# A change to a kernel

A Trainium2 kernel in raw Bass. Each change is traced through the code before it is run; then its result is given, and at the end why.

## The inputs

From the reference program:

~~~python
D_MODEL = 1024
BATCH = 1
SEQ = 1024
DEPTH = 1
ML_H = 4
ML_HD = D_MODEL // 8
ML_W = ML_H * ML_HD
ML_CONV = 4
ML_CHUNK = 64
ATT_H = 8
ATT_KV = 2
ATT_HD = 64
ATT_W = ATT_H * ATT_HD
WINDOW = 128
ATT_BLOCK = WINDOW
ROPE_THETA = 10000.0
MIX_W = ML_W + ATT_W
IN_COLS = 4 * ML_W + 2 * ML_H + ATT_W + 2 * ATT_KV * ATT_HD
D_FF = 2816
FFN_CONV = 3
N_MOD = 6
RMS_EPS = 1e-6
HEAD_DIM = 64
N_Q_HEADS = 8
N_KV_HEADS = 2
Q_PER_KV = N_Q_HEADS // N_KV_HEADS
ATTN_WIDTH = N_Q_HEADS * HEAD_DIM
KV_WIDTH = N_KV_HEADS * HEAD_DIM
ROPE_PAIRS = HEAD_DIM // 4
Q_BLOCK = 128
POOL_WINDOWS = (2, 4, 8, 16)
N_POOL_GROUPS = len(POOL_WINDOWS)
POOL_WIDTH = D_MODEL - ATTN_WIDTH
POOL_GROUP_DIM = POOL_WIDTH // N_POOL_GROUPS
MIX_WIDTH = ATTN_WIDTH + POOL_WIDTH
IN_WIDTH = ATTN_WIDTH + 2 * KV_WIDTH + POOL_WIDTH
D_FF_2 = ((8 * D_MODEL // 3 + 255) // 256) * 256
GRID_W = 64
EPS = 1e-6
_drawn_inputs = setup_inputs
def setup_inputs(seed=0):
    out = dict(first_inputs(seed))
    for name, value in second_inputs(seed + 1).items():
        if name != "x":
            out[name + "_2"] = value
    return out
def setup_inputs(seed=0):
    import zlib
    import numpy as np
    out = dict(_drawn_inputs(seed))
    spreads = {}
    factors = {'pre_mix_g': 3.751,
     'ml_conv_b': 8.0,
     'ml_i_b': 200.0,
     'ml_norm_g': 7.46,
     'attn_sinks': 8.0,
     'attn_norm_g': 4.042,
     'post_mix_g': 3.787,
     'pre_ffn_g': 2.773,
     'ffn_conv_b': 6.994,
     'post_ffn_g': 3.962,
     'norm1_g_2': 2.774,
     'q_norm_g_2': 8.0,
     'k_norm_g_2': 8.0,
     'pool_b_2': 6.442,
     'pool_scale_2': 3.127,
     'norm2_g_2': 7.709}
    for name, (base, spread) in spreads.items():
        noise = np.random.default_rng([zlib.crc32(name.encode()), seed]).standard_normal(out[name].shape)
        drawn = base * np.exp(spread * noise) if base else spread * noise
        out[name] = __import__('jax').numpy.asarray(drawn.astype(out[name].dtype))
    for name, factor in factors.items():
        out[name] = (out[name] * factor).astype(out[name].dtype)
    return out
~~~

## The kernel

This version passes the check below. Parts that the changes do not touch are left out, as marked.

~~~python
import math
from contextlib import ExitStack
import concourse.bass as bass
from concourse import mybir
F32 = mybir.dt.float32
F32R = mybir.dt.float32r
ALU = mybir.AluOpType
ACT = mybir.ActivationFunctionType
AX = mybir.AxisListType
P = 128
D = 1024
T = 1024
DK = D // P
NB = T // P
# ... lines 15 to 17 left out
ML_H = 4
ML_W = ML_H * P
GATE_COL = 4 * ML_W
# ... lines 21 to 27 left out
N_IN = 22
# ... lines 29 to 48 left out
class At:
    def __init__(self, off, i=None, per=0):
        self.off, self.i, self.per = off, i, per
    def __add__(self, k):
        return At(self.off + k, self.i, self.per)
    def val(self, mul=1, add=0):
        return self.off * mul + add if self.i is None else self.i * (self.per * mul) + (self.off * mul + add)
    def half(self, mul=1, add=0):
        return At(self.off // 2, self.i, self.per // 2).val(mul, add)
# ... lines 58 to 69 left out
        self.eng, self.sem, self.n, self.box = eng, sem, start[0], start
# ... lines 71 to 74 left out
    def wait(self, back=0):
# ... lines 76 to 80 left out
def block_kernel(nc, a, out):
    ctx = ExitStack()
    with ctx:
# ... lines 84 to 86 left out
        def sem(name):
            if name not in sems:
                sems[name] = cleared.pop() if cleared else ctx.enter_context(nc.semaphore(name))
            return sems[name]
# ... lines 91 to 115 left out
        with nc.sbuf_tensor("chunk_work", [P, DK * T], F32) as chunk_work:
            pass
        hhi = sb("hhi", [P, DK, T], F32R)
# ... lines 119 to 121 left out
        cbuf = sb("cbuf", [P, 4, T])
# ... lines 123 to 143 left out
        spill = nc.dram_tensor("spill", (P, 6, T), F32, kind="Internal").ap()
        q_parts = nc.dram_tensor("query_parts", (P, NB, 4, 2, P), F32, kind="Internal").ap()
        loaded = [sem("weights_loaded0"), sem("weights_loaded1")]
        hi_done, lo_done = sem("weights_hi"), sem("weights_lo")
        used = sem("tiles_multiplied")
        up_free = sem("up_free")
# ... lines 150 to 152 left out
        def load(sp, w, src):
# ... lines 154 to 158 left out
            sp.dma_start(dst, src).then_inc(loaded[w.off % RAW], 16)
        def split_hi(act, w):
            act.wait_ge(loaded[w.off % RAW], w.half(16, 16))
            act.wait_ge(used, w.val(add=1))
            nc.scalar.activation(whi[:, w.off % RING, :], raw[:, w.off % RAW, :], ACT.Copy).then_inc(hi_done, 1)
# ... lines 164 to 167 left out
        def split_hi_half(act, w, part, gate, n, done):
# ... lines 169 to 172 left out
            else:
                act.wait_ge(used, w.val(add=1))
# ... lines 175 to 185 left out
        def multiplied(eng, w):
            eng.wait_ge(used, w.val(add=1 + RING))
        def columns(w_dram, j, skip=0):
            return w_dram[0].rearrange("(k p) c -> p k c", p=P)[:, :, bass.ds(j.val(P, skip), P)]
        def ff_source(w, base, wg, wv, v0, wd):
# ... lines 191 to 199 left out
            if kind < 4:
                j = At(pair + kind // 2, w.i, per)
                return columns(wg, j) if kind % 2 == 0 else columns(wv, j, v0)
            return wd[0][bass.ds(At(pair + kind - 4, w.i, per).val(P), P), :]
        def tile_source(w):
# ... lines 205 to 211 stand in the diff
                return ff_source(w, T_FF, a["w_up"], a["w_up"], FF, a["w_down"])
            if o < T_OUT2:
                r = o - T_IN2
                return columns(a["w_in_2"], w + ((4 if r < 2 else 5 if r < 5 else -5 if r < 9 else -3) - T_IN2))
            if o < T_FF2:
                return columns(a["w_out_2"], w + (-T_OUT2))
            return ff_source(w, T_FF2, a["w_gate_2"], a["w_up_2"], 0, a["w_down_2"])
        def product(pe, acc, w):
# ... lines 220 to 229 left out
            mm.then_inc(used, 1)
        def half(h):
            return slice(h * HALF, (h + 1) * HALF)
        def product_by_tiles(pe, acc, w, between, passed=None):
            s = w.off % RING
            pe.wait_ge(lo_done, w.val(add=1 + RAW))
            for k in range(DK):
# ... lines 237 to 244 left out
                if k == DK - 1:
                    mm.then_inc(used, 1)
                elif passed:
                    mm.then_inc(passed, 1)
        def product_half(acc, w, h, ks=range(DK)):
# ... lines 250 to 268 left out
        def pair_products(pe, w, op_lo, u0, after_two=None):
            for t in range(2):
                pe.wait_ge(up_free, u0 + t + 1)
# ... lines 272 to 302 left out
        par_turned, par_copied, c_done = sem("params_turned"), sem("params_copied"), sem("c_turned")
# ... lines 304 to 308 left out
        ADA_FIRST = 2
# ... lines 310 to 322 left out
        LN_EXP = "natural_log_exp_and_others"
        def coef_col(c, k):
            return coef[:, 8 * c + k:8 * c + k + 1]
        class Norm:
# ... lines 327 to 337 left out
            def sp(self, sp):
                if self.park:
                    if self.y is not None:
                        sp.wait_ge(self.x_sum, DK)
                    sp.dma_start(x_park, self.src).then_inc(self.parked, 16)
# ... lines 343 to 346 left out
            def act(self, act):
# ... lines 348 to 357 left out
                for k in range(DK):
                    act.wait_ge(self.scaled, last * DK + k + 1)
                    if self.shift is None:
                        ins = nc.scalar.activation(hhi[:, k, :], cbuf[:, k % 2, :], ACT.Copy)
                    else:
                        ins = nc.scalar.activation(hhi[:, k, :], cbuf[:, k % 2, :], ACT.Identity, bias=self.shift(k))
# ... lines 364 to 373 left out
            def dve(self, dve):
                src, y, last = self.src, self.y, self.rounds - 1
# ... lines 376 to 389 left out
                for k in range(DK + 1):
# ... lines 391 to 396 left out
                    if k >= 1:
                        j = k - 1
                        dve.wait_ge(self.op_hi, j + 1)
                        if self.shift is None:
                            ins = nc.vector.tensor_tensor(hlo[:, j, :], cbuf[:, j % 2, :],
                                                          hhi[:, j, :].bitcast(F32), ALU.subtract)
                        else:
                            ins = nc.vector.scalar_tensor_tensor(
# ... lines 405 to 410 left out
        with nc.Block("setup") as block:
            @block.gpsimd
            def _(pool):
# ... lines 414 to 436 left out
            def _(sp):
# ... lines 438 to 458 left out
                for g in range(2):
                    src = a["w_in"][0].rearrange("(k p) c -> p k c", p=P)[:, :, GATE_COL + 4 * g:GATE_COL + 4 * g + 4]
# ... lines 461 to 464 left out
            def _(pe):
# ... lines 466 to 502 left out
            def _(act):
# ... lines 504 to 509 left out
                for name, k in PAR_ROWS:
                    if not name.startswith("pad"):
                        src = srcs[name] if name in srcs else a[name].rearrange("a (j p) -> (a j) p", p=P)
# ... lines 513 to 533 left out
            def _(dve):
# ... lines 535 to 562 left out
        class HalfNorm:
# ... lines 564 to 594 left out
            def columns(self, r, k, h):
                return slice(0, T) if r == 0 and k < self.full else half(h)
# ... lines 597 to 646 left out
            def dve_operands(self, dve, h, ks):
                tok, n0 = half(h), h * DK
                for k in ks:
# ... lines 650 to 657 left out
                    if k >= 1:
                        j = k - 1
                        dve.wait_ge(self.op_hi, n0 + j + 1)
                        if self.shift is None:
                            ins = nc.vector.tensor_tensor(hlo[:, j, tok], cbuf[:, j % 2, tok],
                                                          hhi[:, j, tok].bitcast(F32), ALU.subtract)
                        else:
                            ins = nc.vector.scalar_tensor_tensor(
# ... lines 666 to 668 left out
            def act_operands(self, act, h, ks):
                tok = half(h)
                for k in ks:
                    act.wait_ge(self.scaled, h * DK + k + 1)
                    if self.shift is None:
                        ins = nc.scalar.activation(hhi[:, k, tok], cbuf[:, k % 2, tok], ACT.Copy)
                    else:
                        ins = nc.scalar.activation(hhi[:, k, tok], cbuf[:, k % 2, tok], ACT.Identity, bias=self.shift(k))
                    ins.then_inc(self.op_hi, 1)
            def park(self, sp):
                for h in range(2):
                    sp.wait_ge(self.x_sum, (h + 1) * DK)
                    sp.dma_start(x_park[:, :, half(h)], self.src[:, :, half(h)]).then_inc(self.parked, 16)
            def pe_quad(self, pe, w, early=None):
# ... lines 683 to 687 left out
                for h in range(2):
                    tok = half(h)
                    for k in range(DK):
# ... lines 691 to 695 left out
                        for t in range(2):
# ... lines 697 to 701 left out
                            if h == 1 and k == DK - 1:
                                mm.then_inc(used, 1)
                    for t in (2, 3):
# ... lines 705 to 712 left out
                        if h == 1:
                            mm.then_inc(used, 1)
        qk, vt = ar(0, DK, T), ar(32, ML_H, T)
        hml = qk[:, 0:ML_H, :]
# ... lines 717 to 721 left out
        late_rows = (6 - ADA_FIRST) * DK
        LATE_FROM = 8
        row_z, row_i, row_a, row_w, row_m, row_c = (
            arena[0:ML_H, kb * 256:kb * 256 + T] for kb in (32, 36, 40, 44, 60, 64))
        col_space = gateF[:, :, :].rearrange("p a b -> p (a b)")
        cols = col_space[:, 0:P].rearrange("p (a c h) -> p a c h", a=4, h=ML_H)
        decay = col_space[:, P:P + ML_H * NB].rearrange("p (h c) -> p h c", c=NB)
        m0 = small[0:ML_H, 44:52]
        rows_dram = nc.dram_tensor("gate_rows", (ML_H, T), F32, kind="Internal").ap()
        gains_dram = nc.dram_tensor("gain_rows", (ML_H, T), F32, kind="Internal").ap()
        gains_stored = sem("gain_rows_stored")
        KEY_SCALE = math.log(float(P) ** -0.5)
        tap, conv, conv_step = sem("ml_tap"), sem("ml_conv"), sem("ml_conv_step")
        spilled = [sem(f"spilled{i}") for i in range(4)]
        tables_in, raw_copied, rotated, rope_step = (sem("rope1_" + x) for x in ("tables", "copied", "rotated", "steps"))
        query_hi, query_lo = sem("query_hi"), sem("query_lo")
        hi_stored = [sem("query_hi_stored0"), sem("query_hi_stored1")]
# ... lines 739 to 743 left out
        gate_sum, gate_row, rows_stored = sem("gate_sum"), sem("gate_rows"), sem("gate_rows_stored")
        g_dve, g_act, g_pe = sem("gates_vector"), sem("gates_scalar"), sem("gates_turned")
# ... lines 746 to 760 stand in the diff
        def tok(c):
            return slice(c * P, (c + 1) * P)
        def exponents(dve, c):
            dve.wait_ge(rows_in[c // 2], 16)
            nc.vector.tensor_tensor(row_bc[:, :, tok(c)], row_bc[:, :, tok(c)],
                                    causal[:, :].unsqueeze(1).to_broadcast([P, ML_H, P]), ALU.add).then_inc(masked, 1)
        def exponentials(act, c):
            act.wait_ge(masked, c + 1)
            for h in range(ML_H):
                ins = nc.scalar.activation(row_bc[:, h, tok(c)], row_bc[:, h, tok(c)], ACT.Exp, bias=cols[:, 0, c, h:h + 1])
            ins.then_inc(decayed, 1)
        def in_sp(sp):
# ... lines 773 to 775 left out
            for t in range(4, N_IN + 4):
                load(sp, At(t), tile_source(At(t)))
                for n in late_at(t - 2):
                    if n == 0:
                        sp.wait_ge(rope_step, 3 * len(ROPED))
                    if n >= 3:
# ... lines 782 to 788 stand in the diff
                        two = slice(c * P, (c + 2) * P)
                        sp.dma_start(row_bc[:, :, two], rows_dram[:, two].partition_broadcast(P))\
# ... lines 791 to 794 left out
        def in_pe(pe):
# ... lines 796 to 814 left out
            for t in range(2, N_IN):
                pe.wait_ge(up_free, t + 1)
# ... lines 817 to 835 left out
        def in_act(act):
            norm_mix.act(act)
            act.wait_ge(gate_loaded, 32)
            nc.scalar.activation(gateR[:, 0, :, :], gateF[:, :, :], ACT.Copy).then_inc(gate_hi, 1)
            for t in range(2):
                split_hi(act, At(t + AHEAD))
            for t in range(N_IN):
                if t >= 2:
                    split_hi(act, At(t + AHEAD))
                if 4 <= t < 8:
                    n = t - 4
                    act.wait_ge(rope_step, 3 * n + 6)
                    if n >= 2:
# ... lines 849 to 857 stand in the diff
                if kind == "qkv":
                    if t >= 4:
                        act.wait_ge(spilled[t % 4], 16)
                    nc.scalar.activation(c, acc, ACT.Copy).then_inc(up_free, 1)
                    act.wait_ge(up_free, t + 3)
                    act.sem_inc(raw_copied, 1)
                elif kind == "conv":
                    if t < 10:
                        act.wait_ge(spilled[t % 4], 48 if t >= 8 else 32)
                    elif t < 12:
                        act.wait_ge(hi_stored[t % 2], 64)
                        act.wait_ge(query_lo, 4)
                    nc.scalar.activation(c, acc, ACT.Identity, scale=conv_w(t - 6, 3),
                                         bias=par_col("ml_conv_b", t - 6)).then_inc(tap, 1)
# ... lines 872 to 882 stand in the diff
                if t == 1:
                    act.wait_ge(gate_sum, 1)
# ... lines 885 to 888 left out
                if t == 2:
                    act.wait_ge(g_dve, 4)
                    nc.scalar.activation(row_a, row_a, ACT.Exp, scale=-1.0).then_inc(g_act, 1)
                    act.wait_ge(g_act, 1)
                    nc.scalar.activation(row_a, row_a, ACT.Ln, bias=onesF[0:ML_H, 0:1]).then_inc(g_act, 1)
                if t == 5:
                    act.wait_ge(g_dve, 12)
                    nc.scalar.activation(row_w, row_w, ACT.Exp).then_inc(g_act, 1)
                    nc.scalar.activation(row_z, row_z, ACT.Exp).then_inc(g_act, 1)
                    nc.scalar.activation(row_m, row_m, ACT.Exp, scale=-1.0).then_inc(g_act, 1)
        def in_dve(dve):
            n = [0]
            def link(ins):
                ins.then_inc(g_dve, 1)
                n[0] += 1
                dve.wait_ge(g_dve, n[0])
# ... lines 905 to 916 left out
            def gates_first():
                nc.vector.memset(row_c, 1.0).then_inc(g_dve, 1)
                n[0] += 1
                dve.wait_ge(g_dve, n[0])
# ... lines 921 to 946 left out
            for t in range(N_IN):
# ... lines 948 to 957 left out
                if kind_of(t) == "conv":
                    acc, c = up[t % 2], cbuf[:, t % 4, :]
                    dve.wait_ge(tap, t - 5)
                    for d in (1, 2, 3):
                        if d > 1:
                            dve.wait_ge(conv_step, 2 * (t - 6) + d - 1)
                        nc.vector.scalar_tensor_tensor(out=c[:, d:T], in0=acc[:, 0:T - d], scalar=conv_w(t - 6, 3 - d),
                                                       in1=c[:, d:T], op0=ALU.mult, op1=ALU.add)\
                          .then_inc(up_free if d == 3 else conv_step, 1)
                if t == 7:
# ... lines 968 to 970 left out
                    nc.vector.tensor_copy(decay[:, :, :].rearrange("p h c -> p (h c)"),
                                          gates_out[:, P:P + ML_H * NB]).then_inc(g_dve, 1)
# ... lines 973 to 978 left out
                        dve.wait_ge(late_reduced, seg - 1)
                    add_ada_row(late_acc[seg % 2], late_row[m % 3], k).then_inc(late_added, 1)
# ... lines 981 to 988 stand in the diff
                    for c, gain, seg in ((1, "post_mix_g", 2), (2, "pre_ffn_g", 4), (3, "post_ffn_g", 5)):
                        gains(c, gain, seg)
        def in_pool(pool):
            for t in range(2):
# ... lines 993 to 996 left out
                pool.dma_start(spill[:, 4 + t, :], cbuf[:, t, :]).then_inc(spilled[t], 16)
            def query(n):
# ... lines 999 to 1002 left out
                store_query(pool, n, 0, hi.bitcast(F32), hi_stored[n % 2])
                pool.wait_ge(query_lo, n + 1)
                store_query(pool, n, 1, c, spilled[t % 4])
            query(0)
            pool.wait_ge(g_dve, 8)
            pool.dma_start(rows_dram, row_a).then_inc(rows_stored, 16)
            query(1)
            query(2)
# ... lines 1011 to 1019 stand in the diff
        VA = P + 1
        work_at = [0]
        def work(*shape):
            n, at = math.prod(shape), work_at[0]
# ... lines 1024 to 1033 stand in the diff
        THREE = 3 * VA
        ps_main = [up[0][:, i * HALF:i * HALF + THREE].rearrange("p (h b) -> p h b", b=VA) for i in range(2)]
# ... lines 1036 to 1038 left out
        ps_s, ps_t = heads(down[1][:, 0:512]), heads(down[1][:, 512:1024])
# ... lines 1040 to 1045 left out
            sp.dma_start(gain_rows[c % 3], gains_dram[:, c * P:(c + 1) * P].partition_broadcast(P)).then_inc(gains_in[c % 3], 16)
        qa = ar(16, 4, T)
# ... lines 1048 to 1077 stand in the diff
                if c >= 3:
                    pool.wait_ge(c_main, c - 1)
                nc.gpsimd.tensor_tensor(gained[c % 2], qk[:, 0:ML_H, tok(c)], gain_rows[c % 3], ALU.mult).then_inc(c_gained, 1)
            def values(c):
                pool.wait_ge(c_tokens, c + 1)
                if c >= 2:
                    pool.wait_ge(c_update, c - 1)
                nc.gpsimd.tensor_tensor(value_w[c % 2], value_tok[c % 2],
# ... lines 1086 to 1093 stand in the diff
            multiplied(pool, At(N_IN - 1))
            nc.gpsimd.memset(value_tok[0][:, :, P:VA], 1.0)
# ... lines 1096 to 1103 left out
            keys.pool_zeros(pool)
# ... lines 1105 to 1111 left out
        def chunk_act(act, keys):
            def tokens(c):
# ... lines 1114 to 1117 left out
                if c < NB - 1:
                    nc.scalar.activation(key_tok[c % 2], ps_k, ACT.Copy)
# ... lines 1120 to 1128 stand in the diff
                v = stats[c % 2][1]
                act.wait_ge(c_sq, c + 1)
# ... lines 1131 to 1138 stand in the diff
            for c in range(NB):
                if c + 2 < NB:
# ... lines 1141 to 1154 stand in the diff
                mm.then_inc(c_turned, 1)
            def update(c):
# ... lines 1157 to 1161 left out
                for h in range(ML_H):
                    mm = nc.tensor.matmul(update_of(h), key_tok[c % 2][:, h, :], value_w[c % 2][:, h, :],
                                          start=True, stop=True)
                mm.then_inc(c_update, 1)
            def outputs(c):
                pe.wait_ge(c_weights, c + 1)
# ... lines 1168 to 1175 left out
                for h in range(ML_H):
                    mm = nc.tensor.matmul(main_of(c, h), weights_[c % 2][:, h, :], value_tok[c % 2][:, h, :],
# ... lines 1178 to 1182 left out
            def turn_back(c):
                pe.wait_ge(c_scaled, c + 1)
                if c:
                    pe.wait_ge(c_done, c)
                for h in range(ML_H):
                    mm = nc.tensor.transpose(ps_t[:, h, :], scaled[c % 2][:, h, :], identF[:, :])
                mm.then_inc(c_out, 1)
# ... lines 1190 to 1196 stand in the diff
            update(0)
            for c in range(NB):
# ... lines 1199 to 1205 left out
            pe.wait_ge(kv_in[1], 16)
            keys.pe(pe)
            turn_back(NB - 2)
            return lambda: turn_back(NB - 1)
        def chunk_dve(dve, keys):
            def weigh(c):
# ... lines 1212 to 1215 left out
                nc.vector.tensor_tensor(weights_[c % 2], row_bc[:, :, tok(c)], ps_s, ALU.mult).then_inc(c_weights, 1)
# ... lines 1217 to 1219 left out
            def new_state(c):
                old, new = state[c % 2], state[(c + 1) % 2]
                dve.wait_ge(c_update, c + 1)
                if c == 0:
                    nc.vector.tensor_copy(new[:, 0:3, :], ps_update)
                    ins = nc.vector.tensor_copy(new[:, 3, :], ps_last_update)
                else:
                    dve.wait_ge(c_state, c)
                    for h in range(ML_H):
                        ins = nc.vector.scalar_tensor_tensor(out=new[:, h, :], in0=old[:, h, :],
                                                             scalar=decay[:, h, c:c + 1], in1=update_of(h),
                                                             op0=ALU.mult, op1=ALU.add)
                ins.then_inc(c_state, 1)
            def denominators(c):
                r, low = stats[c % 2][0], cols[:, 3, c, :]
                parts = ((slice(0, 3), ps_main[c % 2][:, :, P]), (slice(3, 4), last_head[c % 2][:, P:VA]))
                dve.wait_ge(c_last, c + 1)
                for hs, d in parts:
                    nc.vector.tensor_tensor(r[:, hs], d, low[:, hs], ALU.max).then_inc(c_den, 1)
                for i, (hs, d) in enumerate(parts):
                    dve.wait_ge(c_den, 5 * c + i + 1)
                    nc.vector.scalar_tensor_tensor(out=r[:, hs], in0=d, scalar=-1.0, in1=r[:, hs], op0=ALU.mult,
                                                   op1=ALU.max).then_inc(c_den, 1)
                dve.wait_ge(c_den, 5 * c + 4)
                nc.vector.reciprocal(r, r).then_inc(c_den, 1)
            def scale(c):
                r, v = stats[c % 2]
                dve.wait_ge(c_rstd, c + 1)
                if c >= 2:
                    dve.wait_ge(c_out, c - 1)
                nc.vector.tensor_tensor(v, v, r, ALU.mult).then_inc(c_scaled_by, 1)
                dve.wait_ge(c_scaled_by, c + 1)
                nc.vector.tensor_tensor(scaled[c % 2][:, 0:3, :], ps_main[c % 2][:, :, 0:P],
                                        v[:, 0:3].unsqueeze(2).to_broadcast([P, 3, P]), ALU.mult)
                nc.vector.tensor_scalar(scaled[c % 2][:, 3, :], last_head[c % 2][:, 0:P], v[:, 3:4], None, ALU.mult)\
                  .then_inc(c_scaled, 1)
# ... lines 1256 to 1262 stand in the diff
            weigh(1)
            for c in range(NB):
# ... lines 1265 to 1279 stand in the diff
        cos_t, sin_t = ar(40, T), ar(44, T)
        gflat = gateR[:, :, :, :].rearrange("p i a b -> p (i a b)")
        hflat, lflat = hhi[:, :, :].rearrange("p k t -> p (k t)"), hlo[:, :, :].rearrange("p k t -> p (k t)")
        def attention(name, full, stage, ka, va):
# ... lines 1284 to 1286 left out
            ptile = ML_H * P
# ... lines 1288 to 1312 left out
            S = {x: sem(f"{name}_{x}") for x in names}
            sink_neg, sink_pos = down[1][:, HALF:HALF + 8], down[1][:, HALF + 8:HALF + 16]
            class Keys:
                def act_key(self, act, g, r):
                    nc.scalar.activation(khh[64 * r:64 * r + 64, g, pad:kn], ka[64 * g:64 * g + 64, :],
                                         ACT.Copy).then_inc(S["keys"], 1)
# ... lines 1319 to 1323 left out
                def act_values(self, act):
                    act.wait_ge(S["vturned"], 1)
                    nc.scalar.activation(vall[:, pad // P:, :, 64:128], self.turned(), ACT.Copy).then_inc(S["vhi"], 1)
# ... lines 1327 to 1329 left out
                def pool_key(self, pool, g):
                    pool.wait_ge(S["keys"], 2 * g + 2)
# ... lines 1332 to 1338 left out
                def dve_keys(self, dve, g):
                    dve.wait_ge(S["keys"], 2 * g + 2)
                    nc.vector.tensor_tensor(klo[0:64, g, pad:kn], ka[64 * g:64 * g + 64, :],
                                            khh[64 * g:64 * g + 64, g, pad:kn].bitcast(F32), ALU.subtract).then_inc(S["klo"], 1)
# ... lines 1343 to 1350 left out
            lead = stage(Keys())
            ps_t = down[0]
            ps_o = [down[1][:, 0:512], down[1][:, 512:1024] if full else down[1][:, 0:512]]
            def query_blocks(eng, ahead, body):
                ahead()
                body(At(0), True)
                with eng.Fori(0, 3) as i:
                    body(At(1, i, 2), True)
                    body(At(2, i, 2), True)
                body(At(7), False)
# ... lines 1361 to 1397 left out
            q_in = [[sem(f"{name}_queries{j}_{b}") for b in range(2)] for j in range(parts)]
            first_block = At(0)
            with nc.Block(name) as block:
                @block.sync
                def _(sp):
                    def fetch(n):
                        q = qsts[n.off % 2].rearrange("p j s t -> p (j s t)").bitcast(F32)
                        w = 1024 // parts
                        src = q_parts[:, bass.ds(n.val(), 1), :, :, :].rearrange("p n j s t -> p (n j s t)")
                        ge(sp, S["scores"], unit(n, 0), -per_n)
                        if n.off == 1:
                            sp.wait_ge(S["scores"], 1)
                        for j in range(parts):
                            if full and n.off == 0 and n.i is None:
                                lead.sp_query(sp, j)
                            sp.dma_start(q[:, j * w:(j + 1) * w], src[:, j * w:(j + 1) * w]).then_inc(q_in[j][n.off % 2], 16)
# ... lines 1414 to 1421 stand in the diff
                        n, e = norm(n, e)
                        u, sl = unit(n, e), e % 2
                        act.wait_ge(S["neg_max"], u.val(add=1))
                        ge(act, S["turned"], At(2 * u.off, u.i, 2 * u.per), -2)
                        if full:
                            nc.scalar.activation(prob[sl], up[sl][:, :], ACT.Exp, scale=SC, bias=st[:, sl, 4:5],
                                                 accum_out=st[:, sl, 8:9]).then_inc(S["exp"], 1)
                        else:
                            for r in range(4):
                                nc.scalar.activation(prob[sl][:, r * wk:(r + 1) * wk], up[sl][:, r * wk:(r + 1) * wk],
                                                     ACT.Exp, scale=SC, bias=st[:, sl, 4 + r:5 + r],
# ... lines 1433 to 1435 left out
                    def ahead():
                        lead.act(act)
                        exponentials(At(0), 0)
                    def body(n, more):
                        for e in range(per_n):
# ... lines 1441 to 1447 left out
                            for h in range(2):
                                act.wait_ge(S["turned"], u.val(2, h + 1))
                                nc.scalar.activation(half_of(pths[(e // units) % 2], e, h), half_src(h),
                                                     ACT.Copy).then_inc(S["p_hi"], 1)
# ... lines 1452 to 1460 left out
                    def take_out(n, gr, g):
                        act.wait_ge(S["pv"], gr.val(add=1))
                        for half in range(2):
                            o_ = ps_o[side(gr)][0:64, :].rearrange("p (j s t) -> p j s t", s=2, t=P)[:, :, half, :]
                            ins = nc.scalar.activation(qa[64 * half:64 * half + 64, 2 * g:2 * g + 2, tokens(n)], o_,
                                                       ACT.Copy)
                        ins.then_inc(S["out"], 1)
                    def copy_out(gr):
                        act.wait_ge(S["pv"], gr.val(add=1))
                        ge(act, S["out"], gr)
                        nc.scalar.activation(otmp[0:64, :], ps_o[side(gr)][64:128, :], ACT.Copy).then_inc(S["out_copy"], 1)
                    query_blocks(act, ahead, body)
                @block.gpsimd
                def _(pool):
# ... lines 1475 to 1483 left out
                    def body(n, more):
# ... lines 1485 to 1499 left out
                def _(pe):
                    def scores(n, e, first=False):
# ... lines 1502 to 1514 left out
                        else:
                            mask = 0 if n.off == 0 and n.i is None else 1
                            keys = bass.ds(n.val(P), 2 * P)
# ... lines 1518 to 1529 left out
                    def turn(n, e):
                        u, sl = unit(n, e), e % 2
                        pe.wait_ge(S["scaled"], u.val(add=1))
                        for h in range(2):
                            ge(pe, S["p_lo"], At(2 * u.off + h, u.i, 2 * u.per), -1)
                            for k in range(4):
                                src = prob[sl][:, (4 * h + k) * P:(4 * h + k + 1) * P] if full else \
# ... lines 1537 to 1573 left out
                    def body(n, more):
# ... lines 1575 to 1593 left out
                def _(dve):
# ... lines 1595 to 1628 left out
                    def outputs(n, gr, g):
                        dve.wait_ge(S["out_copy"], gr.val(add=1))
                        for half in range(2):
                            o_ = ps_o[side(gr)][0:64, :].rearrange("p (j s t) -> p j s t", s=2, t=P)[:, :, half, :]
                            t_ = otmp[0:64, :].rearrange("p (j s t) -> p j s t", s=2, t=P)[:, :, half, :]
                            ins = nc.vector.tensor_tensor(qa[64 * half:64 * half + 64, 2 * g:2 * g + 2, tokens(n)],
                                                          o_, t_, ALU.add)
                        ins.then_inc(S["out"], 1)
# ... lines 1637 to 1646 left out
                    def body(n, more):
                        for e in range(per_n):
                            if full and n.off == 0 and n.i is None:
                                lead.dve_unit(dve, e)
# ... lines 1651 to 1660 left out
                    query_blocks(dve, ahead, body)
        lasting = ("weights_loaded0", "weights_loaded1", "weights_hi", "weights_lo", "tiles_multiplied", "up_free",
                   "dve_step", "spilled0", "spilled1", "spilled2", "spilled3", "gate_rows_stored", "gain_rows_stored",
                   "query_hi_stored0", "query_hi_stored1")
        used_up = [n for n in sems if n not in lasting]
# ... lines 1666 to 1674 stand in the diff
                self.keys.act_values(act)
                act.wait_ge(c_done, NB)
                for i in range(2):
                    act.wait_ge(spilled[i], 64)
            def pool(self, pool):
                in_pool(pool)
                chunk_pool(pool, self.keys)
                pool.wait_ge(c_done, NB)
            def pe(self, pe):
                in_pe(pe)
                self.last_turn = chunk_pe(pe, self.keys)
# ... lines 1686 to 1688 left out
            def dve(self, dve):
                in_dve(dve)
                chunk_dve(dve, self.keys)
                dve.wait_ge(c_done, NB)
            def dve_second(self, dve):
                self.keys.dve_values(dve)
        attention("attn", False, FirstLead, cbuf[:, 2, :], cbuf[:, 3, :])
        class Mix:
# ... lines 1697 to 1703 left out
            def act(self, act):
                def hi(j):
                    nc.scalar.activation(hhi[:, j, :], self.tile(j), ACT.Copy).then_inc(self.op_hi, 1)
# ... lines 1707 to 1709 left out
                for j in range(4):
                    nc.scalar.activation(cbuf[:, j, :], self.tile(4 + j), ACT.Square).then_inc(self.squared, 1)
# ... lines 1712 to 1716 left out
                nc.scalar.activation(r, down[1][:, :], ACT.Ln, bias=eps, scale=1.0 / 512).then_inc(self.log_done, 1)
                act.wait_ge(self.log_done, 1)
                nc.scalar.activation(r, r, ACT.Exp, scale=-0.5).then_inc(self.rstd_done, 1)
# ... lines 1720 to 1753 left out
            def sp(self, sp):
                sp.wait_ge(self.lead.op_lo, DK)
                sp.dma_start(xt, x_park).then_inc(self.back, 16)
                for t in range(4, DK + 4):
                    load(sp, At(self.base + t), tile_source(At(self.base + t)))
# ... lines 1759 to 1855 left out
        def feed_forward(name, base, y, conv_gelu, lead, norm, tail=None, next_w=None, finish=None):
# ... lines 1857 to 1903 left out
            def sp_program(sp):
                def fetch(w):
                    load(sp, w, tile_source(w))
# ... lines 1907 to 2289 left out
        class Pooling:
# ... lines 2291 to 2294 left out
            def sp(self, sp):
                sp.dma_start(edge_t, a["edge"]).then_inc(self.loaded, 16)
                sp.dma_start(pool_wt, a["pool_w_2"][0].rearrange("g c d -> c g d")).then_inc(self.loaded, 16)
# ... lines 2298 to 2343 left out
            def act(self, act, g):
                act.wait_ge(self.product_done, g + 1)
                nc.scalar.activation(pool_u[:, g, :], down[g % 2][:, :], ACT.Identity, bias=coef[:, 32 + g:33 + g],
                                     scale=par_col("pool_scale_2", g)).then_inc(self.biased, 1)
# ... lines 2348 to 2364 left out
            def sp(self, sp):
                ffn1.sp(sp)
                sp.wait_ge(used, T_IN2 + RING)
                pooling.sp(sp)
                sp.dma_start(cos_t, a["rope"][:, 2, :]).then_inc(tables, 16)
                sp.dma_start(sin_t, a["rope"][:, 3, :]).then_inc(tables, 16)
                for t in range(4, N_IN2 + 4):
                    load(sp, At(t + T_IN2), tile_source(At(t + T_IN2)))
                    if t >= 11:
                        self.store(sp, t - 11)
# ... lines 2375 to 2671 left out
            def sp(self, sp):
                for b in range(NB):
                    sp.wait_ge(self.copied, b + 1)
                    if b >= NB // 2:
                        sp.wait_ge(self.other, b - NB // 2 + 1)
                    sp.dma_start(out_v[b], rows[:, b, :]).then_inc(self.stored, 16)
                sp.wait_ge(self.stored, 16 * NB)
        ffn2 = feed_forward("ffn2", T_FF2, xt, False, out2, norm2_2, finish=Output())
        with nc.Block("ffn2") as block:
            @block.sync
            def _(sp):
                ffn2.sp(sp)
            @block.tensor
            def _(pe):
                ffn2.pe(pe)
            @block.scalar
            def _(act):
                ffn2.act(act)
            @block.vector
            def _(dve):
                ffn2.dve(dve)
            @block.gpsimd
            def _(pool):
# ... lines 2695 to 2731 left out
~~~

## The check

Each version is built for the chip and then run in the instruction-level simulator with its race detector on. The run must end, and the outputs must be finite and agree with the reference within bounds. A version can fail by a data race, a semaphore race, a deadlock, NaN or inf, wrong values, a read of memory that it has not written, or a refusal by the build. The simulator fills memory that was never written with NaN and refuses most reads of bytes that still belong to an earlier tile.

## Change 1, to the kernel above

~~~diff
--- before.py
+++ after.py
@@ -205,7 +205,8 @@
             o = w.off
             if o < T_OUT:
                 r = o - T_IN
-                return columns(a["w_in"], w + (20 if r < 2 else 14 if r < 6 else -6), 8 if r < 6 else 0)
+                shift = 20 if r < 2 else 14 if r < 6 else -6 if r < 14 else -2 if r < 18 else -10
+                return columns(a["w_in"], w + shift, 8 if r < 6 else 0)
             if o < T_FF:
                 return columns(a["w_out"], w + (-T_OUT))
             if o < T_IN2:
@@ -746,15 +747,16 @@
         gates_out = down[1]
         ROPED = (0, 2, 3, 4, 5)
         def kind_of(t):
-            return "qkv" if t < 6 else "conv" if t < 14 else "v" if t < 18 else "o"
+            return "qkv" if t < 6 else "conv" if t < 14 else "o" if t < 18 else "v"
         def chunks(row):
             return row.rearrange("h (c t) -> h c t", t=P)
         def conv_w(j, tapno):
             return par[:, PAR["ml_conv_w"] + 8 * tapno + j:PAR["ml_conv_w"] + 8 * tapno + j + 1]
         def late_at(t):
-            return range(max(0, 3 * (t - LATE_FROM)), max(0, min(late_rows, 3 * (t - LATE_FROM + 1))))
+            return range(max(0, 4 * (t - LATE_FROM)), max(0, min(late_rows, 4 * (t - LATE_FROM + 1))))
         def late_closed(t):
             return [n // DK for n in late_at(t) if n % DK == DK - 1]
+        EXP_FROM = 18
         row_bc = ar(48, ML_H, T)
         rows_in = [sem(f"chunk_rows{i}") for i in range(NB // 2)]
         masked, decayed = sem("chunk_exponents"), sem("chunk_exponentials")
@@ -782,7 +784,7 @@
                         sp.wait_ge(late_added, n - 2)
                     sp.dma_start(late_row[n % 3], ada_rows(ADA_FIRST + n // DK, n % DK))\
                       .then_inc(late_loaded[n % 3], 16)
-                if t == N_IN + 2:
+                if t == N_IN - 1:
                     sp.wait_ge(rows_stored, 16)
                     sp.wait_ge(late_reduced, 6 - ADA_FIRST)
                     for c in range(0, NB, 2):
@@ -849,9 +851,11 @@
                         act.wait_ge(hi_stored[n % 2], 32)
                         act.wait_ge(query_lo, n - 1)
                     nc.scalar.activation(query_hi_of[n % 2], cbuf[:, (t - 2) % 4, :], ACT.Copy).then_inc(query_hi, 1)
-                if t >= N_IN - 2:
-                    act.wait_ge(g_dve, 13)
-                    for c in range(4 * (t - N_IN + 2), 4 * (t - N_IN + 3)):
+                if t in (EXP_FROM + 1, EXP_FROM + 2):
+                    if t == EXP_FROM + 1:
+                        nc.scalar.preload_act_table_set(LN_EXP)
+                        act.wait_ge(g_dve, 13)
+                    for c in range(4 * (t - EXP_FROM - 1), 4 * (t - EXP_FROM)):
                         exponentials(act, c)
                 multiplied(act, At(t))
                 c, acc, kind = cbuf[:, t % 4, :], up[t % 2][:, :], kind_of(t)
@@ -872,11 +876,11 @@
                     act.wait_ge(up_free, t + 3)
                     nc.scalar.activation(qk[:, t - 6, :], c, ACT.Silu).then_inc(conv, 1)
                 elif kind == "v":
-                    if t == 14:
+                    if t == 18:
                         act.wait_ge(rows_stored, 16)
                         act.wait_ge(gains_stored, 16)
                         act.wait_ge(g_pe, 1)
-                    nc.scalar.activation(vt[:, t - 14, :], acc, ACT.Copy).then_inc(up_free, 1)
+                    nc.scalar.activation(vt[:, t - 18, :], acc, ACT.Copy).then_inc(up_free, 1)
                 else:
                     act.wait_ge(conv, 8)
                     nc.scalar.activation(c, acc, ACT.Sigmoid).then_inc(up_free, 1)
@@ -981,8 +985,8 @@
                 for seg in late_closed(t - 2):
                     dve.wait_ge(late_reduced, seg + 1)
                     modulate(ADA_FIRST + seg, down[1][:, seg * DK:(seg + 1) * DK]).then_inc(late_done, 1)
-                if t == N_IN - 2:
-                    for c in range(NB):
+                if t in (EXP_FROM, EXP_FROM + 1):
+                    for c in range(4 * (t - EXP_FROM), 4 * (t - EXP_FROM + 1)):
                         exponents(dve, c)
                 if t == N_IN - 1:
                     dve.wait_ge(late_done, 6 - ADA_FIRST)
@@ -1011,9 +1015,9 @@
             pool.wait_ge(g_act, 4)
             pool.dma_start(gains_dram, row_w).then_inc(gains_stored, 16)
             query(3)
-            for t in range(18, N_IN):
+            for t in range(14, 18):
                 pool.wait_ge(up_free, t + 3)
-                pool.dma_start(spill[:, t - 18, :], cbuf[:, t % 4, :]).then_inc(spilled[t % 4], 16)
+                pool.dma_start(spill[:, t - 14, :], cbuf[:, t % 4, :]).then_inc(spilled[t % 4], 16)
         n_up[0] += N_IN
         def heads(v, width=P):
             return v.rearrange("p (h t) -> p h t", t=width)
@@ -1024,10 +1028,10 @@
             work_at[0] += n
             v = chunk_work[:, at:at + n]
             return v.rearrange("p (a b) -> p a b", b=shape[1]) if len(shape) == 2 else v
-        weights_, key_tok, gate_tok, scaled = ([work(ML_H, P) for _ in range(2)] for _ in range(4))
+        weights_, key_tok, scaled = ([work(ML_H, P) for _ in range(2)] for _ in range(3))
+        gate_tok = [work(ML_H, P) for _ in range(3)]
         value_tok, value_w, state = ([work(ML_H, VA) for _ in range(2)] for _ in range(3))
         last_head = [work(VA) for _ in range(2)]
-        squares_c = work(ML_H, P)
         stats = [[work(ML_H) for _ in range(2)] for _ in range(2)]
         gained = [lead_work[:, 6912 + 512 * i:7424 + 512 * i].rearrange("p (h t) -> p h t", t=P) for i in range(2)]
         gain_rows = [ar(64 + 2 * i, ML_H, P) for i in range(3)]
@@ -1048,30 +1052,32 @@
         ka, va = ar(32, T), ar(36, T)
         kvq = ar(16, 6, T)
         c_scaled_by = sem("chunk_scale")
-        gate_in, kv_in = [sem("chunk_gates0"), sem("chunk_gates1")], [sem("chunk_key_in"), sem("chunk_value_in")]
+        gate_in, kv_in = [sem(f"chunk_gates{i}") for i in range(3)], [sem("chunk_key_in"), sem("chunk_value_in")]
         c_turned, c_tokens, c_weights, c_values, c_gain = (
             sem("chunk_" + x) for x in ("turned", "tokens", "weights", "values", "gains"))
         c_main, c_update, c_out = (sem("chunk_" + x) for x in ("outputs", "update", "out_turned"))
         c_state, c_zero, c_last, c_den, c_sq, c_log, c_rstd, c_scaled, c_done, c_gained = (
             sem("chunk_" + x) for x in ("state", "ones", "last_head", "den", "squares", "logs", "rstd", "scaled",
                                         "done", "gained"))
-        def chunk_sp(sp):
+        def chunk_sp(sp, first_query):
             for i in (2, 3):
                 sp.wait_ge(spilled[i], 48)
                 sp.dma_start(cbuf[:, i, :], spill[:, i + 2, :]).then_inc(kv_in[i - 2], 16)
             for i in range(2):
                 sp.wait_ge(spilled[i], 64)
-            sp.wait_ge(used, N_IN)
-            for b in range(2):
+            multiplied(sp, At(N_IN - 1))
+            for b in range(3):
                 sp.dma_start(gate_tok[b], spill[:, 0:4, tok(b)]).then_inc(gate_in[b], 16)
+            for i in range(2):
+                sp.wait_ge(hi_stored[i], 64)
+            first_query()
             for c in range(2, NB):
                 if c + 2 < NB:
                     sp.wait_ge(c_gained, c - 1)
                     gain_load(sp, c + 2)
-                sp.wait_ge(c_done, c - 1)
-                sp.dma_start(gate_tok[c % 2], spill[:, 0:4, tok(c)]).then_inc(gate_in[c % 2], 16)
-            for i in range(2):
-                sp.wait_ge(hi_stored[i], 64)
+                if c >= 3:
+                    sp.wait_ge(c_done, c - 2)
+                    sp.dma_start(gate_tok[c % 3], spill[:, 0:4, tok(c)]).then_inc(gate_in[c % 3], 16)
         def chunk_pool(pool, keys):
             def gained_queries(c):
                 pool.wait_ge(gains_in[c % 3], 16 * ((c - 1) // 3 + 1))
@@ -1086,8 +1092,8 @@
                                         cols[:, 1, c, :].unsqueeze(2).to_broadcast([P, ML_H, VA]),
                                         ALU.mult).then_inc(c_values, 1)
             def gains_of(c):
-                pool.wait_ge(gate_in[c % 2], 16 * (c // 2 + 1))
-                nc.gpsimd.tensor_tensor(gate_tok[c % 2], gate_tok[c % 2],
+                pool.wait_ge(gate_in[c % 3], 16 * (c // 3 + 1))
+                nc.gpsimd.tensor_tensor(gate_tok[c % 3], gate_tok[c % 3],
                                         par_col("ml_norm_g", 0, 4).unsqueeze(2).to_broadcast([P, ML_H, P]),
                                         ALU.mult).then_inc(c_gain, 1)
             pool.wait_ge(g_dve, 13)
@@ -1120,9 +1126,10 @@
                 nc.scalar.activation(value_tok[c % 2][:, :, 0:P], ps_v, ACT.Copy).then_inc(c_tokens, 1)
             def squares_of(c):
                 act.wait_ge(c_den, 5 * c + 5)
+                act.wait_ge(c_weights, c + 1)
                 for h in range(ML_H):
                     src = main_of(c, h)[:, 0:P] if h < 3 else last_head[c % 2][:, 0:P]
-                    ins = nc.scalar.activation(squares_c[:, h, :], src, ACT.Square,
+                    ins = nc.scalar.activation(row_bc[:, h, tok(c)], src, ACT.Square,
                                                scale=stats[c % 2][0][:, h:h + 1], accum_out=stats[c % 2][1][:, h:h + 1])
                 ins.then_inc(c_sq, 1)
             def rstd(c):
@@ -1131,8 +1138,6 @@
                 nc.scalar.activation(v, v, ACT.Ln, bias=eps, scale=1.0 / P).then_inc(c_log, 1)
                 act.wait_ge(c_log, c + 1)
                 nc.scalar.activation(v, v, ACT.Exp, scale=-0.5).then_inc(c_rstd, 1)
-            nc.scalar.preload_act_table_set(LN_EXP)
-            act.wait_ge(g_dve, 13)
             tokens(0)
             tokens(1)
             act.wait_ge(kv_in[0], 16)
@@ -1141,14 +1146,16 @@
                     tokens(c + 2)
                 squares_of(c)
                 rstd(c)
-                if 2 <= c < 6:
-                    keys.act_key(act, (c - 2) // 2, c % 2)
+                if c < 4:
+                    keys.act_key(act, c // 2, c % 2)
         def chunk_pe(pe, keys):
             def turn(c):
                 if c:
                     pe.wait_ge(c_tokens, c)
                     pe.wait_ge(c_weights, c)
                 for h in range(ML_H):
+                    if c == 0:
+                        pe.wait_ge(up_free, N_IN - 1 + h)
                     nc.tensor.transpose(ps_k[:, h, :], qk[:, 4 + h, tok(c)], identF[:, :])
                     nc.tensor.transpose(ps_v[:, h, :], vt[:, h, tok(c)], identF[:, :])
                     mm = nc.tensor.matmul(ps_s[:, h, :], qk[:, 4 + h, tok(c)], qk[:, h, tok(c)], start=True, stop=True)
@@ -1190,7 +1197,6 @@
             pe.wait_ge(conv, 8)
             pe.wait_ge(late_done, 6 - ADA_FIRST)
             pe.wait_ge(g_dve, 13)
-            pe.wait_ge(up_free, N_IN)
             turn(0)
             turn(1)
             pe.wait_ge(up_free, N_IN + 2)
@@ -1256,7 +1262,7 @@
             def gated(c):
                 dve.wait_ge(c_out, c + 1)
                 dve.wait_ge(c_gain, c + 1)
-                nc.vector.tensor_tensor(hml[:, :, tok(c)], ps_t, gate_tok[c % 2], ALU.mult).then_inc(c_done, 1)
+                nc.vector.tensor_tensor(hml[:, :, tok(c)], ps_t, gate_tok[c % 3], ALU.mult).then_inc(c_done, 1)
             multiplied(dve, At(N_IN - 1))
             keys.dve_pads(dve)
             weigh(0)
@@ -1265,15 +1271,18 @@
                 last_of(c)
                 if c + 1 < NB:
                     new_state(c)
-                denominators(c)
+                    if c:
+                        scale(c - 1)
+                    denominators(c)
+                else:
+                    denominators(c)
+                    scale(c - 1)
                 if c >= 2:
                     gated(c - 2)
-                if c:
-                    scale(c - 1)
                 if c + 2 < NB:
                     weigh(c + 2)
-                else:
-                    keys.dve_keys(dve, c + 2 - NB)
+                if c in (3, 5):
+                    keys.dve_keys(dve, (c - 3) // 2)
             scale(NB - 1)
             gated(NB - 2)
             gated(NB - 1)
@@ -1414,8 +1423,12 @@
                     def body(n, more):
                         if more:
                             fetch(n + 1)
-                    lead.sp(sp)
-                    query_blocks(sp, lambda: fetch(At(0)), body)
+                    if full:
+                        lead.sp(sp)
+                        query_blocks(sp, lambda: fetch(first_block), body)
+                    else:
+                        lead.sp(sp, lambda: fetch(first_block))
+                        query_blocks(sp, lambda: None, body)
                 @block.scalar
                 def _(act):
                     def exponentials(n, e):
@@ -1666,9 +1679,9 @@
         class FirstLead:
             def __init__(self, keys):
                 self.keys = keys
-            def sp(self, sp):
+            def sp(self, sp, first_query):
                 in_sp(sp)
-                chunk_sp(sp)
+                chunk_sp(sp, first_query)
             def act(self, act):
                 in_act(act)
                 chunk_act(act, self.keys)
~~~

### Trace

1. Hunks in order.
- tile_source: `shift` selects w_in columns for tiles 14..21.
- kind_of: "o" and "v" swap. late_at: 4 rows per tile. EXP_FROM = 18.
- in_sp: row_bc loads move from loop 24 to loop 21.
- in_act: exponentials at t=19,20 with the table preload and g_dve wait. v is indexed by t-18.
- in_dve: exponents at t=18,19. in_pool: o stores for t=14..17.
- chunk_work: three gate_tok slots, no squares_c.
- Semaphores: gate_in has three. chunk_sp: new order, `multiplied`, early `first_query()`.
- gains_of and gated: c%3. squares_of writes row_bc.
- chunk_act: preload and wait removed, act_key at c=0..3. chunk_pe: waits per head.
- chunk_dve: scale(c-1) ahead of denominators(c), dve_keys at c=3,5.
- attention SP and FirstLead.sp: pass the first fetch.

2. Columns. Before, r>=6 used w-6: conv 0..7, v 8..11, o 12..15. Now r=14..17 uses -2, giving 12..15 (o), and r=18..21 uses -10, giving 8..11 (v). The skip of 8 stays for r<6 only. This agrees with kind_of, `vt[:, t - 18, :]` and `spill[:, t - 14, :]`.

3. cbuf slots. o tiles 14,15,16,17 use slots 2,3,0,1, as 18..21 did. Could sigmoid at t=14 overwrite conv tile 10 in slot 2? `act.wait_ge(conv, 8)` covers all eight Silu reads. Pool waits up_free>=t+3: 17 for t=14. Tile 13's increment comes from DVE, but ACT waited up_free>=16 before its Silu, so 17 can only come from the sigmoid. Spilled totals stay 48,48 for slots 2,3 and 64,64 for 0,1. The v tiles do not touch cbuf, so the key and value loads into slots 2,3 after spilled>=48 are safe.

4. Region of vt (kb 32..48). It holds row_z, row_i, row_a, row_w. The waits rows_stored, gains_stored, g_pe move with the first v tile to t=18. This is later than before with the same guards.

5. Late rows. 32 rows at 4 per tile occupy late_at(8..15). SP issues them at loops 10..17 with three buffers. Can four rows in three buffers stall? At loop 10, n=3 waits late_added>=1. SP has already issued load(10), so tile 8 can finish, and ACT at t=8 splits tile 10 if AHEAD is 2, which fits loads starting at 4 with two raw slots. If DVE adds late_at(t), as `late_closed(t - 2)` suggests, m=0 is added at t=8 and n=3 goes out. At loop 11, n=7 needs 5 added, supplied by m=4 at DVE t=9, where tile 11 is already loaded. The last trip, n=31 at loop 17, needs 29. The exact DVE call and AHEAD are left out. Segments close at t=9,11,13,15, so modulate falls at 11,13,15,17, before t=21. The first reduction into down[1] follows DVE t=9, after the gates_out copy at t=7.

6. row_bc (kb 48..64) overlaps row_m at 60. The load keeps `rows_stored` and `late_reduced` 4. Late reductions depend on DVE additions after the t=7 copy of the turned gates, so row_m is finished. Does DVE at t=18 wait on something behind itself? SP needs load(21), that is raw slot 1 free after tile 19 is split, at iteration 17 for an AHEAD of 2. The row DMAs then issue, and DVE finishes exponents 0..3. ACT t=19 needs masked 1..4, ACT t=20 needs 5..8 from DVE t=19, whose split of tile 21 comes from ACT at the start of t=19. No cycle appears.

7. Activation tables. Sigmoid ends at t=17. The preload at t=19 precedes Exp; v uses Copy. The Trainium skill on ScalarE says copy is filler in every set. The removed g_dve>=13 wait in chunk_act is covered by the same engine's wait at t=19.

8. chunk_work: weights_, key_tok, scaled take 6*512=3072; gate_tok 1536; six of 516 make 3096; last_head 258; stats 16. The sum is 7978 of 8192 words, equal to before.

9. Is the gate load into chunk_work, which shares hhi's place, early? Old `used, N_IN` leaned on tile 21 being a stored o tile. With v last that would fail, but `multiplied(sp, At(N_IN - 1))` waits used>=N_IN+RING, all products. Closed.

10. Gate slots. c=0,1,2 are loaded first. c=3 reuses slot 0 after c_done>=1, c=7 reuses slot 1 after c_done>=5 (c=4 gated). The gate_in thresholds 16*(c//3+1) are 16,16,16,32,32,32,48,48. Each slot has one DMA in flight. All four o tiles are stored by the spilled waits.

11. PE turn(0). Tile 18+h gives up_free 21+h, and N_IN-1+h is 21+h. The first product using `up` is still behind up_free>=N_IN+2. ps_s in down[1] is behind late_done 4, and tile evacuation reads only `up`.

12. Squares into row_bc[:, h, tok(c)]. The last reader is weigh(c); `act.wait_ge(c_weights, c + 1)` orders it. For c=0 weigh(0) precedes the loop; for c=7 weigh(7) is issued at DVE c=5. The write is SBUF fp32, legal for ScalarE.

13. DVE reorder. At c=1 scale(0) needs c_rstd>=1, that is ACT iteration 0: tokens(2), which needs turn(2) with c_weights>=2, done before the loop. At middle c=4, scale(3) needs ACT iteration 3 with tokens(5), turn(5), c_weights>=5, done at DVE c=2. c_out>=2 needs turn_back(1), whose scale ran at c=2 and whose c_done>=1 came from gated(0) at c=2. At c=7, no new_state, then denominators(7), scale(6). stats[(c-1)%2] and stats[c%2] differ. c_den stays 5 per chunk.
Could squares_of(c) overwrite v while scale(c-2) reads it? c_den>=5c+5 comes after scale(c-2) on DVE, which itself waited c_scaled_by. Closed.

14. Keys. ACT makes pairs at c=0,1 and c=2,3, so S["keys"] is 2, then 4. DVE reads at c=3 and c=5. ka is guarded by kv_in[0]. Where khh and klo lie is left out. Their pads are written right after `multiplied`, before weigh(0), which suggests separate space.

15. First query fetch. Its source needs hi_stored 64 twice and the lo halves. spilled 48,48,64,64 covers the lo halves. Destination qsts is left out. It was written after c_done 6 and is now written near the start. Products are complete through `multiplied`, but whether qsts overlaps a chunk buffer such as row_bc, vt or gained cannot be seen. At(0) is fetched once: body fetches n+1 only, and `lambda: None` replaces the old start.

16. Weighing. The counts, slots, waits and space all close. The swap brought its companions: the stronger matmul wait, the c_weights wait and the per-head waits. The riskiest new access is the fetch into qsts, followed by the squares in row_bc, which `act.wait_ge(c_weights, c + 1)` closes. The remaining risk sits in undisclosed buffer placement, where a data race would be the likely failure. The forecast is a pass.

Verdict before the run: it passes the check (chance of passing: 77 in 100).

### Result

The version passed the check. It also gave the right result on a Trainium2 chip.

## Why change 1 passed

A near version failed with a data race:

~~~text
RaceCondition: Single-core race (core 0)
WRITE(chunk_work) without proper synchronization with prior op READ(hhi) which is PE instruction #1246, but this WRITE is only synchronized with PE instructions through #1234. The current op is SDMA packets on HWDGE queue of SP (qSPDynamicHW) engines 0,1,2,3,4,5,6,7,8,9,10,11,12,13,14,15 (#98 on engine 0).
Prior Instruction I-2709 :  PE Matmult out=[dt.float32@ps1_set:[[1024, 128], [1, 512]]] in=[dt.float32r@hhi_set+3072:[[8192, 128], [1, 512]], dt.float32r@wlo_set+1408:[[4096, 128], [1, 128]]] start_tensor_calc=False stop_tensor_calc=False tile_size=(128, 128) tile_position=(0, 0) 
[cut]
~~~

From that version to this one:

~~~diff
--- before.py
+++ after.py
@@ -1066,5 +1066,5 @@
             for i in range(2):
                 sp.wait_ge(spilled[i], 64)
-            sp.wait_ge(used, N_IN)
+            multiplied(sp, At(N_IN - 1))
             for b in range(3):
                 sp.dma_start(gate_tok[b], spill[:, 0:4, tok(b)]).then_inc(gate_in[b], 16)
~~~

The easiest place to break was the reload of `gate_tok`. It is carved from `chunk_work`, which shares its bytes with `hhi`, the moving operand of the input products.

`split_hi` waits `used` at `w.val(add=1)` before refilling a ring slot, while `multiplied` waits `w.val(add=1 + RING)`. The counter therefore runs RING ahead of the tiles. `sp.wait_ge(used, N_IN)` means 22, which proves tile 21 - RING and not tile 21.

With the "o" tiles last, `spilled` at 64 covered the gap. The stores of tiles 20 and 21 came after their Sigmoid, and that came after their products. Once "o" moves to 14..17, `spilled` proves nothing about the four "v" tiles, whose products still read `hhi`.

The near version kept the weak wait. Its message names the pair: an SP-queue WRITE to `chunk_work` against PE instruction #1246 reading `hhi_set`, with PE ordered only through #1234. The one line that differs, `multiplied(sp, At(N_IN - 1))`, waits for 22 + RING, so every product has finished.

The rule comes from the code's counter offset and the message. The Trainium skill's DMA page adds that any semaphore wait happens on the issuing sequencer, so nothing later holds the transfer back.

The trace in hindsight. The forecast was right. Step 9 decided it: the old wait would fail "with v last", and `multiplied` needs used>=N_IN+RING, which is 22 + RING. The near run confirms the first half, and the passing run the second. 

Recounted: `chunk_work` holds 7978 words before and after. `gate_in` thresholds are 16, 16, 16, 32, 32, 32, 48, 48. The last late row needs 29 additions.

Step 5 rested on the unprinted DVE call and AHEAD, step 14 on a guess about `khh` and `klo`, and step 15 on the unprinted place of `qsts`. The clean run, with its race detector on, settles those three for the simulator. On the chip only a right result is shown.

To carry over. When the order of work items changes, check each wait on a counter with a built-in offset, here `used`, against the last item's real completion. Look also for a second wait, here `spilled`, that covered the gap only because of the old order.
